# A change to a kernel

A Trainium2 kernel in Tile. Each change is traced through the code before it is run; then its result is given, and at the end why.

## The inputs

From the reference program:

~~~python
D_MODEL = 1024
BATCH = 1
SEQ = 1024
DEPTH = 1
HEAD_DIM = 64
N_ATTN_HEADS = 16
D_ATTN = N_ATTN_HEADS * HEAD_DIM
N_RWKV_HEADS = D_MODEL // HEAD_DIM
D_RWKV = N_RWKV_HEADS * HEAD_DIM
ROPE_DIM = HEAD_DIM // 4
ROPE_THETA = 500000.0
DILATED_GROUPS = ((128, 1), (512, 4), (2048, 16))
BLOCK = 128
DECAY_LORA = 64
ICLR_LORA = 64
GATE_LORA = 128
D_FF = -(-8 * D_MODEL // (3 * 256)) * 256
RMS_EPS = 1e-6
GN_EPS = 64e-5
N_BRANCHES = 2
D_SHIFTED = 3 * D_RWKV + DECAY_LORA + ICLR_LORA + GATE_LORA
D_IN_PROJ = 3 * D_ATTN + D_SHIFTED + N_BRANCHES * D_MODEL
kernel_name = "hybrid_dilated_attn_rwkv7_block"
_drawn_inputs = setup_inputs
def setup_inputs(seed: int = 0) -> dict:
    key = jax.random.key(seed)
    ks = jax.random.split(key, 22)
    f32 = jnp.float32
    L = DEPTH
    def nrm(k, shape, scale):
        return jax.random.normal(k, shape, f32) * scale
    return {
        "x": nrm(ks[0], (BATCH, SEQ, D_MODEL), 1.0),
        "norm_mix_g": 1.0 + nrm(ks[1], (L, D_MODEL), 0.02),
        "w_in": nrm(ks[2], (L, D_MODEL, D_IN_PROJ), D_MODEL ** -0.5),
        "shift_mu": jax.random.uniform(ks[3], (L, D_SHIFTED), f32),
        "decay_w0": jax.random.uniform(ks[4], (L, D_RWKV), f32, -6.0, 1.0),
        "decay_w2": nrm(ks[5], (L, DECAY_LORA, D_RWKV), 0.1 * DECAY_LORA ** -0.5),
        "iclr_a0": nrm(ks[6], (L, D_RWKV), 0.1),
        "iclr_a2": nrm(ks[7], (L, ICLR_LORA, D_RWKV), 0.1 * ICLR_LORA ** -0.5),
        "gate_g2": nrm(ks[8], (L, GATE_LORA, D_RWKV), GATE_LORA ** -0.5),
        "k_k": 0.85 + nrm(ks[9], (L, D_RWKV), 0.02),
        "k_a": 1.0 + nrm(ks[10], (L, D_RWKV), 0.02),
        "r_k": nrm(ks[11], (L, N_RWKV_HEADS, HEAD_DIM), 0.1),
        "ln_x_w": 1.0 + nrm(ks[12], (L, D_RWKV), 0.02),
        "ln_x_b": nrm(ks[13], (L, D_RWKV), 0.02),
        "proj_attn": nrm(ks[14], (L, D_ATTN, D_MODEL), D_ATTN ** -0.5),
        "proj_rwkv": nrm(ks[15], (L, D_RWKV, D_MODEL), D_RWKV ** -0.5),
        "w_out": nrm(ks[16], (L, D_MODEL, D_MODEL), D_MODEL ** -0.5),
        "norm_ffn_g": 1.0 + nrm(ks[17], (L, D_MODEL), 0.02),
        "ffn_w_gate": nrm(ks[18], (L, D_MODEL, D_FF), D_MODEL ** -0.5),
        "ffn_w_up": nrm(ks[19], (L, D_MODEL, D_FF), D_MODEL ** -0.5),
        "ffn_w_down": nrm(ks[20], (L, D_FF, D_MODEL), D_FF ** -0.5),
        "norm_final_g": 1.0 + nrm(ks[21], (D_MODEL,), 0.02),
    }
def setup_inputs(seed=0):
    import zlib
    import numpy as np
    out = dict(_drawn_inputs(seed))
    spreads = {}
    factors = {'norm_mix_g': 4.18,
     'decay_w2': 64.0,
     'iclr_a0': 4.132,
     'iclr_a2': 4.331,
     'k_k': 200.0,
     'k_a': 8.0,
     'ln_x_w': 200.0,
     'ln_x_b': 200.0,
     'norm_ffn_g': 31.512,
     'norm_final_g': 20.729}
    for name, (base, spread) in spreads.items():
        noise = np.random.default_rng([zlib.crc32(name.encode()), seed]).standard_normal(out[name].shape)
        drawn = base * np.exp(spread * noise) if base else spread * noise
        out[name] = __import__('jax').numpy.asarray(drawn.astype(out[name].dtype))
    for name, factor in factors.items():
        out[name] = (out[name] * factor).astype(out[name].dtype)
    return out
~~~

## The kernel

This version passes the check below. Parts that the changes do not touch are left out, as marked.

~~~python
from contextlib import ExitStack
import numpy as np
import concourse.bass as bass
import concourse.tile as tile
from concourse import mybir
from concourse.masks import make_identity
F32 = mybir.dt.float32
F32R = mybir.dt.float32r
BF16 = mybir.dt.bfloat16
AF = mybir.ActivationFunctionType
ALU = mybir.AluOpType
PSUM = bass.MemoryType.PSUM
P = 128
S = 1024
DM = 1024
KT = DM // P
NH = 16
HD = 64
NPAIR = NH // 2
HALF = 512
NF = 2816 // P
L = 64
NCH = HALF // L
NEG = -1.0e30
UNITS = ((0, 0), (1, 0), (0, 1), (1, 1))
LAG = 2
SOFT = 24 + 4 * LAG + 16
EG = 1.0
S0 = 0.3
# ... lines 30 to 36 stand in the diff
    half = 8
    inv = np.float32(500000.0) ** (-np.arange(half, dtype=np.float32) * np.float32(2.0 / 16))
    ang = np.arange(S, dtype=np.float32)[:, None] * inv.astype(np.float32)[None, :]
    cos, sin = np.cos(ang).astype(np.float32).T, np.sin(ang).astype(np.float32).T
    rc = np.ones((P, S), np.float32)
    rs = np.zeros((P, S), np.float32)
    for h in range(2):
        o = h * HD
        rc[o : o + 8] = cos
        rc[o + 8 : o + 16] = cos
        rs[o : o + 8] = -sin
        rs[o + 8 : o + 16] = sin
    d = 7 * P + np.arange(P)[:, None] - np.arange(S)[None, :]
# ... lines 50 to 70 left out
VECS = [
    ("norm_mix_g", 0, 8), ("shift_mu", 8, 26), ("decay_w0", 34, 8), ("iclr_a0", 42, 8),
    ("k_k", 50, 8), ("k_a", 58, 8), ("r_k", 66, 8), ("ln_x_w", 74, 8), ("ln_x_b", 82, 8),
# ... lines 74 to 77 left out
def chain_of(gens):
    for g in gens:
        yield from g
def mixed(*jobs):
    live = [[g, (e - s) / n, s + 0.5 * (e - s) / n] for g, n, s, e in jobs]
    while live:
# ... lines 84 to 90 left out
        yield j[0]
def run(*jobs, first_only=False):
    n = jobs[0][1]
    for g in mixed(*jobs):
        if g is jobs[0][0]:
            n -= 1
            if first_only and n == 0:
                return
class K:
    def __init__(self, ctx, tc, a):
# ... lines 101 to 104 left out
        self.dram = pool("dram", 1, space=bass.MemoryType.DRAM)
        self.hp = pool("h", 1)
        self.psg_ctx = ExitStack()
        self.psg = self.psg_ctx.enter_context(tc.tile_pool(name="psg", bufs=2, space=PSUM, reuse_waits="tile"))
    def setup(self, n0):
        nc, a = self.nc, self.a
        self.xt = [n0.tile([P, DM], F32, tag="xt", name=f"xt{i}", bufs=8) for i in range(8)]
        for i in range(4):
            nc.sync.dma_start(self.xt[i], a["x"][0, i * P : (i + 1) * P, :])
# ... lines 114 to 120 left out
        self.oka = self.const.tile([P, 8], F32, name="oka")
        nc.scalar.preload_act_table_set("sqrt_and_others")
        for names, eng in ((VECS[:1], nc.sync), (VECS[1:], nc.gpsimd)):
            rows = self.wp.tile([P, P], F32, tag="wraw", name=f"rows{len(names)}", bufs=3)
            nc.vector.memset(rows, 0.0)
            for n, o, c in names:
                src = a[n].rearrange("l (c p) -> (l c) p", p=P) if n != "r_k" else a[n].rearrange(
                    "l (c x) d -> (l c) (x d)", x=2)
                eng.dma_start(rows[o : o + c, :], src)
# ... lines 130 to 133 left out
        self.w_lora = self.weights(a["w_in"][0][:, C_LORA : C_LORA + P], "lora")
        for i in range(4, 8):
            nc.sync.dma_start(self.xt[i], a["x"][0, i * P : (i + 1) * P, :])
        mu = self.vec[:, 8:34]
        nc.vector.tensor_scalar(out=self.omu, in0=mu, scalar1=-1.0, scalar2=1.0, op0=ALU.mult, op1=ALU.add)
        ka = self.vec[:, V0["k_a"] : V0["k_a"] + 8]
        nc.vector.tensor_scalar(out=self.oka, in0=ka, scalar1=-1.0, scalar2=1.0, op0=ALU.mult, op1=ALU.add)
    def v(self, name, i):
        o = V0[name] + i
        return self.vec[:, o : o + 1]
    def rstd(self, pool, src, name):
        nc = self.nc
        junk = pool.tile([P, DM], F32, tag="nj", name=f"nj_{name}", bufs=1)
        st = pool.tile([P, 2], F32, tag="nst", name=f"nst_{name}", bufs=4)
        nc.scalar.activation(junk, src, AF.Square, accum_out=st[:, 0:1])
        nc.scalar.activation(st[:, 0:1], st[:, 0:1], AF.Sqrt, bias=self.eps[:, 0:1], scale=1.0 / DM)
# ... lines 150 to 153 left out
    def to_features(self, xs, dst, half, gname, psum):
        nc = self.nc
        hi, lo = dst
        for f in range(KT):
            pt = psum.tile([P, HALF], F32, tag="tr", name=f"trf_{gname}_{half}_{f}")
            for j in range(4):
                nc.tensor.transpose(pt[:, j * P : (j + 1) * P], xs[j][:, f * P : (f + 1) * P], self.ident)
# ... lines 161 to 164 left out
    def weights(self, src, name, lo_eng=None, pools=None):
        nc = self.nc
        src = src.rearrange("(k p) m -> p k m", p=P)
# ... lines 168 to 185 left out
    def gemm_steps(self, w, act, half, name, psum=None):
        nc = self.nc
        hi, lo = act[half]
        pg = (psum or self.psg).tile([P, HALF], F32, tag="g", name=f"pg_{name}_{half}")
# ... lines 190 to 198 left out
    def first_norm(self):
        nc, tc = self.nc, self.tc
        self.h = []
        with tc.tile_pool(name="n0", bufs=1) as pool, tc.tile_pool(name="n0p", bufs=3, space=PSUM) as ps:
            self.setup(pool)
            for half in range(2):
                xs = []
                for j in range(4):
                    i = half * 4 + j
                    xt = self.xt[i]
# ... lines 209 to 213 left out
    def attention(self, oa, fill, ob, pb):
        nc, tc, a = self.nc, self.tc, self.a
        with ExitStack() as ctx:
# ... lines 217 to 230 left out
            for pr in range(NPAIR):
                if pr + 1 < NPAIR:
                    ms = fill.get(pr, ())
# ... lines 234 to 239 left out
    def attn_gemm(self, pr):
        nc, sb, ps, h = self.nc, self.sb, self.ps, self.h
# ... lines 242 to 247 left out
                pt = ps.tile([P, HALF], F32, tag="pt", name=f"ptv{pr}_{u}", bufs=2)
# ... lines 249 to 256 left out
        for u in range(2):
            pg = yield from self.later(self.gemm_steps(w, h, u, f"v{pr}"), put)
# ... lines 259 to 263 left out
    def later(self, g, f):
# ... lines 265 to 272 left out
    def attn_qk(self, pr, kind, off):
        nc, sb, h, stk = self.nc, self.sb, self.h, self.stk
        w_in = self.a["w_in"][0]
        w = self.weights(w_in[:, off + pr * P : off + (pr + 1) * P], f"{kind}{pr}", nc.gpsimd)
        for u in range(2):
            nm = f"{kind}{pr}_{u}"
            cs = slice(u * HALF, (u + 1) * HALF)
            pg = yield from self.gemm_steps(w, h, u, nm)
# ... lines 281 to 292 left out
            for hh in range(2):
# ... lines 294 to 300 left out
                if kind == "q":
                    s2 = sb.tile([P, HALF], F32R, tag=f"sx{hh}", name=f"sx_{nm}_{hh}", bufs=3)
# ... lines 303 to 307 left out
    def attn_scores(self, pr, g, hh):
        nc, sb, ps, nbias, stk = self.nc, self.sb, self.ps, self.nbias, self.stk
        nm = f"{pr}_{g}_{hh}"
        probs = self.probs[pr, g, hh] = []
        for j in range(4):
# ... lines 313 to 319 left out
            for b in range(g + 1):
                n = min(HALF, nk - b * HALF)
                sc = ps.tile([P, HALF], F32, tag="sc", name=f"sc{nm}_{j}_{b}", bufs=3)
                kk = stk[pr, "k", hh, b][:, :n]
# ... lines 324 to 326 left out
                nc.vector.tensor_tensor_reduce(
                    out=pb[:, b * HALF : b * HALF + n], in0=sc[:, :n], in1=nbias[:, bo : bo + n],
                    scale=1.0, scalar=(3.0e38 if last is None else last), op0=ALU.add, op1=ALU.min,
# ... lines 330 to 339 left out
    def attn_values(self, pr, g, hh, oa):
        nc, sb, ps = self.nc, self.sb, self.ps
        nm = f"{pr}_{g}_{hh}"
        probs, vt = self.probs[pr, g, hh], self.vt[pr]
        if hh == 0:
            self.ob[g] = sb.tile([P, HALF], F32, tag="ob", name=f"ob{pr}_{g}", bufs=2)
        ob = self.ob[g]
# ... lines 347 to 349 left out
        for kb in range(nkb + LAG):
            if kb < nkb:
                j0 = max(0, kb - 4 * g)
                c0 = j0 * P
                pt = ps.tile([P, HALF], F32, tag="pt", name=f"pt{nm}_{kb}", bufs=2)
# ... lines 355 to 358 left out
                nc.scalar.copy(ph[:, c0:], pt[:, c0:])
# ... lines 360 to 366 left out
            yield
        A = hh * HD
        nc.scalar.copy(ob[A : A + HD], po[HD:P])
        nc.vector.tensor_tensor(out=ob[A : A + HD], in0=po[0:HD], in1=ob[A : A + HD], op=ALU.add)
        if hh == 1:
            nc.sync.dma_start(oa[pr * P : (pr + 1) * P, g * HALF : (g + 1) * HALF], ob)
    def attn_soft(self, pr, oa):
        for i, (g, hh) in enumerate(UNITS):
# ... lines 375 to 377 left out
            elif pr + 1 < NPAIR:
# ... lines 379 to 381 left out
            jobs = [(self.attn_values(pr, g, hh, oa), nv, 0.0, 1.0)]
            if nxt:
                jobs.append((nxt, 4, s0, e0))
            yield from mixed(*jobs)
    def shifted(self, sb, pg, i, u, prev, tag, nm, bufs):
        nc = self.nc
        tmp = self.wp.tile([P, HALF + 1], F32, tag="sh", name=f"sh_{nm}", bufs=2)
        if u == 0:
            nc.vector.memset(tmp[:, 0:1], 0.0)
        else:
            nc.vector.tensor_copy(tmp[:, 0:1], prev[:, HALF : HALF + 1])
        nc.scalar.activation(tmp[:, 1:], pg, AF.Copy, scale=self.v("shift_mu", i))
        xm = sb.tile([P, HALF], F32, tag=tag, name=f"xm_{nm}", bufs=bufs)
        nc.vector.scalar_tensor_tensor(out=xm, in0=pg, scalar=self.omu[:, i : i + 1], in1=tmp[:, 0:HALF],
                                       op0=ALU.mult, op1=ALU.add)
        return xm, tmp
    def lora(self, sd, ad, gd):
        nc, a, h, sb = self.nc, self.a, self.h, self.rb
        w_in = a["w_in"][0]
        R = (slice(0, HD), slice(HD, P))
        w2, g2 = (sb.tile([P, DM], F32, tag="uv", name=n, bufs=2) for n in ("w2", "g2"))
# ... lines 403 to 405 left out
        whh = sb.tile([P, 2, DM], F32R, tag="ab", name="whh", bufs=2)
        wll = sb.tile([P, DM], F32R, tag="bk", name="wll", bufs=1)
        ghi, glo = (sb.tile([P, DM], F32R, tag="bkt", name=n, bufs=2) for n in ("ghi", "glo"))
        for i, A in enumerate(R):
            for B in R:
                nc.scalar.copy(whh[B, i, :], w2[A])
            nc.vector.tensor_tensor(out=wll[A], in0=w2[A], in1=whh[A, i, :], op=ALU.subtract)
        nc.scalar.copy(ghi, g2)
        nc.vector.tensor_tensor(out=glo, in0=g2, in1=ghi, op=ALU.subtract)
        la, gl = [], []
        for dst, nm, c0, i, tag in ((la, "lora", C_LORA, 24, "rk"), (gl, "glo", C_GLO, 25, "tt")):
            w = self.w_lora if dst is la else self.weights(w_in[:, c0 : c0 + P], nm)
            prev = None
            for u in range(2):
                pg = yield from self.gemm_steps(w, h, u, nm)
                xm, prev = self.shifted(sb, pg, i, u, prev, tag, f"{nm}{u}", 2)
                x2 = sb.tile([P, 2, HALF], F32R, tag=("aab" if dst is la else "sv"), name=f"{nm}x{u}", bufs=2)
                if dst is la:
                    nc.scalar.activation(xm[R[0]], xm[R[0]], AF.Tanh)
                    for j, (A, B) in enumerate((R, R[::-1])):
                        nc.scalar.copy(x2[A, j, :], xm[A])
                        nc.vector.tensor_tensor(out=x2[B, j, :], in0=xm[A], in1=x2[A, j, :], op=ALU.subtract)
                else:
                    nc.scalar.activation(xm, xm, AF.Sigmoid)
                    nc.scalar.copy(x2[:, 0, :], xm)
                    nc.vector.tensor_tensor(out=x2[:, 1, :], in0=xm, in1=x2[:, 0, :], op=ALU.subtract)
                dst.append(x2)
                yield
        n = 0
        for pr in range(NPAIR):
            ms = slice(pr * P, (pr + 1) * P)
            for u in range(2):
                cs = slice(u * HALF, (u + 1) * HALF)
                x, y = la[u], gl[u]
                for kind, dst, bias, parts in (
                    ("w", sd, "decay_w0", ((whh[:, 0, ms], x[:, 0, :]), (wll[R[0], ms], x[R[0], 0, :]))),
                    ("a", ad, "iclr_a0", ((whh[:, 1, ms], x[:, 1, :]), (wll[R[1], ms], x[R[1], 1, :]))),
                    ("g", gd, None, ((ghi[:, ms], y[:, 0, :]), (ghi[:, ms], y[:, 1, :]), (glo[:, ms], y[:, 0, :]))),
                ):
                    pg = self.rp.tile([P, HALF], F32, tag=("pm", "lv", "pm", "st")[n % 4], name=f"pl{kind}{pr}_{u}",
                                      bufs=2 - n % 2)
                    for i, (lhs, rhs) in enumerate(parts):
                        nc.tensor.matmul(pg, lhs, rhs, start=(i == 0), stop=(i == len(parts) - 1))
                    t = sb.tile([P, HALF], F32, tag=("am", "gg", "sy", "sg")[n % 4], name=f"lt{kind}{pr}_{u}", bufs=1)
                    if bias:
                        self.last_sigmoid = nc.scalar.activation(t, pg, AF.Sigmoid, bias=self.v(bias, pr))
                    else:
                        nc.vector.tensor_copy(t, pg)
                    nc.sync.dma_start(dst[ms, cs], t)
                    n += 1
                yield
    def rwkv(self, sd, ad, gd, ob, first, fill):
        nc, tc, a = self.nc, self.tc, self.a
        with ExitStack() as ctx:
            pool = lambda n, b, **k: ctx.enter_context(tc.tile_pool(name=n, bufs=b, reuse_waits="tile", **k))
            self.rc, self.rb = pool("rc", 1), pool("rb", 1)
            self.rp = pool("rp", 1, space=PSUM)
            self.gmask = self.rc.tile([P, P], F32, name="gmask")
            self.bones = self.rc.tile([P, P], F32R, name="bones")
            self.cent = self.rc.tile([P, P], F32, name="cent")
            self.reset = self.rc.tile([P, HALF], BF16, name="reset")
            self.off16 = self.rc.tile([P, L], F32, name="off16")
            nc.sync.dma_start(self.gmask, a["c_gmask"])
            nc.sync.dma_start(self.cent, a["c_bones"])
            nc.gpsimd.dma_start(self.reset, a["c_reset"])
            nc.sync.dma_start(self.off16, a["c_off16"])
            nc.vector.tensor_copy(self.bones, self.cent)
            nc.vector.scalar_tensor_tensor(out=self.cent, in0=self.cent, scalar=-1.0 / HD, in1=self.ident,
# ... lines 474 to 498 stand in the diff
                    jobs.append((self.rwkv_pre(n + 1), 11, 0.0, 1.0))
                if n + 2 < N:
                    jobs.append((self.rwkv_feat(n + 2, dd), 3, 0.4, 1.0))
                run(*jobs)
    def rwkv_gemm(self, pr, kinds):
        nc, a, sb = self.nc, self.a, self.rb
        h = self.h
        for kind in kinds:
            i0 = {"r": 0, "k": 8, "v": 16}[kind]
            c0 = C_SH + (i0 + pr) * P
            w = self.weights(a["w_in"][0][:, c0 : c0 + P], f"s{kind}{pr}", nc.gpsimd)
# ... lines 510 to 517 stand in the diff
        c0 = C_GA + m * P
        w = self.weights(self.a["w_in"][0][:, c0 : c0 + P], f"sg{m}", nc.gpsimd)
        for u in range(2):
            pg = yield from self.gemm_steps(w, self.h, u, f"sg{m}")
            t = self.wp.tile([P, HALF], F32, tag="sh", name=f"gt{m}_{u}", bufs=2)
            nc.scalar.copy(t, pg)
            nc.sync.dma_start(self.gates[m * P : (m + 1) * P, u * HALF : (u + 1) * HALF], t)
            yield
    def head_sums(self, src, nm):
        nc, sb = self.nc, self.rb
        hi = sb.tile([P, HALF], F32R, tag="hsh", name=f"hsh_{nm}", bufs=1)
        lo = sb.tile([P, HALF], F32R, tag="hsl", name=f"hsl_{nm}", bufs=1)
        nc.scalar.copy(hi, src)
        nc.vector.tensor_tensor(out=lo, in0=src, in1=hi, op=ALU.subtract)
        pss = self.rp.tile([P, HALF], F32, tag="st", name=f"pm{nm}", bufs=1)
        nc.tensor.matmul(pss, self.bones, hi, start=True, stop=False)
        nc.tensor.matmul(pss, self.bones, lo, start=False, stop=True)
        return pss
    def rsqrt(self, x, nm):
        nc, sb = self.nc, self.rb
        y = sb.tile([P, HALF], F32, tag="hsh", name=f"rq_{nm}", bufs=1)
        t = sb.tile([P, HALF], F32, tag="hsl", name=f"rt_{nm}", bufs=1)
        nc.scalar.activation(y, x, AF.Ln)
        nc.scalar.activation(y, y, AF.Exp, scale=-0.5)
# ... lines 542 to 564 stand in the diff
        A_.activation(pt[:, :, 1:], ch(sg), AF.Exp, scale=-DECAY)
# ... lines 566 to 602 stand in the diff
            STT(out=ab[A, :, hh, 0, :], in0=ch(kk)[A], scalar=-1.0, in1=pt[A, :, 0:L], op0=ALU.mult, op1=ALU.mult)
            TT(out=ab[A, :, hh, 1, :], in0=ch(r)[A], in1=pt[A, :, 1:], op=ALU.mult)
            TT(out=bk[A, :, hh, :], in0=ch(at)[A], in1=ch(pi)[A], op=ALU.mult)
            TT(out=bk[A, :, 1 - hh, :], in0=ch(k)[A], in1=ch(pi)[A], op=ALU.mult)
        yield
        aab = f("aab", 2, [P, NCH, 2, L])
        for q in range(2):
            q4 = slice(4 * q, 4 * q + 4)
            gs = [pm(f"g{q}{hh}", [P, 4, P]) for hh in range(2)]
            for j in range(4):
                for hh, A, _ in heads:
                    T_.matmul(gs[hh][:, j, :], bk[A, 4 * q + j].rearrange("p i t -> p (i t)"),
                              ab[A, 4 * q + j, hh].rearrange("p i t -> p (i t)"), start=True, stop=True)
            m4 = self.gmask.unsqueeze(1).broadcast_to([P, 4, P])
            for hh, A, B in heads:
                TT(out=aab[A, q4].rearrange("p j i t -> p j (i t)"), in0=gs[hh][A], in1=m4[A], op=ALU.mult)
                dst = ab[B, q4, hh].rearrange("p j i t -> p j (i t)")
                A_.copy(dst, gs[hh][B])
                nc.gpsimd.tensor_tensor(out=dst, in0=dst, in1=m4[B], op=ALU.mult)
        yield
        d1 = self.dram.tile([NCH, 65 * P], F32, tag="d1", name=f"d1_{nm}", bufs=2)
        d2 = self.dram.tile([2, L, 16, 16], F32, tag="d2", name=f"d2_{nm}", bufs=2)
        for hh, A, _ in heads:
            o = hh * 65 * L
            nc.sync.dma_start(d1[:, o : o + L * L].rearrange("c (s t) -> s c t", t=L), aab[A, :, 0, :])
        a16 = f("a16", 1, [L, 16, 16])
        diag = bass.AP(tensor=d1.tensor, offset=d1.offset, ap=[[65 * 16, L], [L, 16], [1, 16]])
        nc.sync.dma_start(a16, diag)
# ... lines 631 to 641 stand in the diff
        for par, src in ((0, H0), (1, H1)):
            for hh, _, B in heads:
                A_.copy(sv[B, par::2, hh, :], pv[src, :, hh, :])
                A_.copy(uv[B, par::2, hh, :], pv[src, :, hh, :])
        bkt = f("bkt", 2, [P, NCH, P])
        for b in range(2):
            pk = pm(f"bk{b}", [P, 4, P])
            for x in range(4):
                T_.transpose(pk[:, x, :], bk[:, 4 * b + x].rearrange("p i t -> p (i t)"), self.ident)
# ... lines 651 to 657 stand in the diff
        tp, tm = f("t16", 1, [L, 2, 16, 16]), f("t16m", 1, [L, 16, 16])
        t16 = tp[:, 0]
        nc.gpsimd.memset(t16, 0.0)
        nc.gpsimd.memset(t16.rearrange("p i j -> p (i j)")[:, ::17], 1.0)
        for j in range(15):
            n_, m_ = 15 - j, j + 1
            TT(out=tm[:, :n_, :m_], in0=a16[:, j, j + 1 :].unsqueeze(2).broadcast_to([L, n_, m_]),
               in1=t16[:, j : j + 1, :m_].broadcast_to([L, n_, m_]), op=ALU.mult)
            TT(out=t16[:, j + 1 :, :m_], in0=t16[:, j + 1 :, :m_], in1=tm[:, :n_, :m_], op=ALU.add)
        V.tensor_copy(tp[:, 1], t16.rearrange("p i j -> p j i"))
        nc.sync.dma_start(d2.rearrange("t x i j -> x t (i j)"), tp.rearrange("x t i j -> x t (i j)"))
        td, tdt = f("td", 1, [P, NCH, 4, 16]), f("tdt", 1, [P, NCH, 4, 16])
        for i, (dst, eng) in enumerate(((td, nc.gpsimd), (tdt, nc.vector))):
            cmp_ = f(f"cmp{i}", 1, [P, NCH, 16])
            nc.sync.dma_start(cmp_, d2[i].rearrange("(c x) i j -> (x i) c j", c=NCH))
            eng.tensor_tensor(out=dst, in0=cmp_.unsqueeze(2).broadcast_to([P, NCH, 4, 16]),
                              in1=self.blk16.unsqueeze(1).unsqueeze(3).broadcast_to([P, NCH, 4, 16]), op=ALU.mult)
        td, tdt = (t.rearrange("p c b j -> p c (b j)") for t in (td, tdt))
        yield
        am = f("am", 1, [P, NCH, L])
        nc.gpsimd.tensor_tensor(out=am, in0=aab[:, :, 0, :],
                                in1=self.off16.unsqueeze(1).broadcast_to([P, NCH, L]), op=ALU.mult)
        wt = am
        tt = f("tt", 2, [P, NCH, L])
        pw = lv("w", [P, NCH, L])
        for c in range(NCH):
            for hh, A, _ in heads:
# ... lines 685 to 691 stand in the diff
            for hh in range(2):
                R = Q[2 * hh]
                T_.matmul(pw[R, c, :], tdt[R, c, 0:32], wt[R, c, 0:32], start=True, stop=True)
        for hh in range(2):
            R = Q[2 * hh]
            TT(out=ta[R], in0=pw[R], in1=td[R, :, 0:32], op=ALU.add)
        pw = lv("tt", [P, NCH, L])
        for c in range(NCH):
            for hh, A, _ in heads:
                T_.matmul(pw[A, c, :], wt[A, c, :], tdt[A, c, :], start=True, stop=True)
        TT(out=tt, in0=pw, in1=tdt, op=ALU.add)
        yield
        w2 = f("w2", 1, [P, NCH, 32])
        pw = lv("w2", [P, NCH, 32])
        for c in range(NCH):
            for hh in range(2):
                R, R1 = Q[2 * hh], Q[2 * hh + 1]
                T_.matmul(pw[R1, c, :], aab[R, c, 0, 32:64], ta[R, c, :], start=True, stop=True)
        for hh in range(2):
            A_.copy(w2[Q[2 * hh + 1]], pw[Q[2 * hh + 1]])
        pw = lv("t2", [P, NCH, 32])
        for c in range(NCH):
            for hh in range(2):
                R, R1 = Q[2 * hh], Q[2 * hh + 1]
                T_.matmul(pw[R, c, :], w2[R1, c, :], tt[R1, c, 32:64], start=True, stop=True)
        for hh in range(2):
            A_.copy(tt[Q[2 * hh], :, 32:64], pw[Q[2 * hh]])
        self.unit[n] = dict(ab=ab, aab=aab, tt=tt, sv=sv, uv=uv, bkt=bkt, rk=rk, pt=pt)
# ... lines 720 to 767 stand in the diff
        pvr = self.head_sums(sq, f"var_{nm}")
# ... lines 769 to 778 stand in the diff
        for u, (hi, lo) in enumerate(halves):
            for k in range(KT):
                pool, tag, b = bufs[n % len(bufs)]
                n += 1
                raw = pool.tile([P, HALF], F32, tag=tag, name=f"or{src.tensor.name}{u}_{k}", bufs=b)
                nc.sync.dma_start(raw, src[k * P : (k + 1) * P, u * HALF : (u + 1) * HALF])
                nc.scalar.copy(hi[:, k, :], raw)
                nc.vector.tensor_tensor(out=lo[:, k, :], in0=raw, in1=hi[:, k, :], op=ALU.subtract)
                if k % 2:
                    yield
    def proj_rwkv(self, ob, pb):
        nc = self.nc
        act = [self.act("ob", u) for u in range(2)]
        yield from self.load_act(ob, act, ((self.wp, "wraw", 3), (self.sb, "rt", 2)))
        for m in range(KT):
            ms = slice(m * P, (m + 1) * P)
            w = self.weights(self.a["proj_rwkv"][0][:, ms], f"pb{m}")
            for u in range(2):
                pg = yield from self.gemm_steps(w, act, u, f"pb{m}")
                t = self.wp.tile([P, HALF], F32, tag="sh", name=f"pbt{m}_{u}", bufs=2)
                nc.vector.tensor_copy(t, pg)
                nc.sync.dma_start(pb[ms, u * HALF : (u + 1) * HALF], t)
                yield
    def merge(self, x1, oa, pb, rest):
        nc, tc, a = self.nc, self.tc, self.a
        NQ = 4
        W = DM // NQ
        wq = []
        def w_quarter(pool, q):
            hi, lo = (pool.tile([P, KT, W], F32R, tag=x, name=f"wo{x}{q}") for x in ("woh", "wol"))
            for k in range(0, KT, 2):
                raw = self.wp.tile([P, 2, W], F32, tag="wraw", name=f"wor{q}_{k}", bufs=3)
                src = a["w_out"][0][k * P : (k + 2) * P, q * W : (q + 1) * W]
                nc.sync.dma_start(raw, src.rearrange("(k p) m -> p k m", p=P))
                nc.scalar.copy(hi[:, k : k + 2, :], raw)
# ... lines 814 to 818 left out
        with pool("woa", 1) as wa, pool("mgq", 2, space=PSUM) as ps:
            with pool("mg", 2) as sb, pool("oa", 1) as op:
                oact = [[op.tile([P, KT, HALF], F32R, name=f"oa{x}{u}") for x in ("hi", "lo")] for u in range(2)]
                for _ in chain_of([self.load_act(oa, oact, [(sb, x, 2) for x in ("sga", "sgb")]), rest]):
# ... lines 823 to 826 left out
                for m in range(KT):
                    ms = slice(m * P, (m + 1) * P)
# ... lines 829 to 833 left out
                    for u in range(2):
                        cs = slice(u * HALF, (u + 1) * HALF)
                        sa, sg = (sb.tile([P, HALF], F32, tag=x, name=f"{x}{m}_{u}") for x in ("sga", "sgb"))
                        t = self.wp.tile([P, HALF], F32, tag="sh", name=f"pbl{m}_{u}", bufs=2)
                        nc.sync.dma_start(t, pb[ms, cs])
                        nc.sync.dma_start(sg, self.gates[DM + m * P : DM + (m + 1) * P, cs])
                        nc.sync.dma_start(sa, self.gates[ms, cs])
                        nc.scalar.activation(sg, sg, AF.Sigmoid)
                        nc.scalar.activation(sa, sa, AF.Sigmoid)
                        nc.gpsimd.tensor_tensor(out=t, in0=t, in1=sg, op=ALU.mult)
                        pg = self.gemm(w, oact, u, f"pa{m}")
                        nc.vector.tensor_tensor(out=sa, in0=pg, in1=sa, op=ALU.mult)
                        nc.vector.tensor_tensor(out=sa, in0=sa, in1=t, op=ALU.add)
                        hi, lo = macts[u]
                        nc.scalar.copy(hi[:, m, :], sa)
                        nc.vector.tensor_tensor(out=lo[:, m, :], in0=sa, in1=hi[:, m, :], op=ALU.subtract)
            with pool("wob", NQ - 1) as wb:
                for q in range(1, NQ):
                    w_quarter(wb, q)
                for q, (whi, wlo) in enumerate(wq):
                    for i in range(8):
                        mhi, mlo = macts[i // 4]
                        ts_ = slice(i % 4 * P, (i % 4 + 1) * P)
                        pt = ps.tile([P, W], F32, tag="wo", name=f"wo{q}_{i}", bufs=3)
# ... lines 858 to 862 left out
                        dst = x1[:, i, q * W : (q + 1) * W]
                        nc.vector.tensor_tensor(out=dst, in0=pt, in1=dst, op=ALU.add)
    def second_norm(self, rp, x1):
        tc, nc = self.tc, self.nc
        acts, raws = [], {}
        with tc.tile_pool(name="n2", bufs=1, side="right", reuse_waits="tile") as pool, \
                tc.tile_pool(name="n2p", bufs=3, space=PSUM, reuse_waits="tile") as ps:
            for half in range(2):
                xs = []
                for j in range(4):
                    i = half * 4 + j
                    r = self.rstd(pool, x1[:, i, :], f"y{i}")
                    xt = pool.tile([P, DM], F32, tag="xt", name=f"yt{i}", bufs=5)
                    nc.vector.tensor_scalar(out=xt, in0=x1[:, i, :], scalar1=r, scalar2=None, op0=ALU.mult)
                    nc.gpsimd.dma_start(self.x1d[i * P : (i + 1) * P, :], x1[:, i, :])
                    xs.append(xt)
                hi, lo = self.act("h2", half)
                acts.append((hi, lo))
                for f in range(KT):
                    pt = ps.tile([P, HALF], F32, tag="tr", name=f"trf_norm_ffn_g_{half}_{f}")
                    for j in range(4):
                        nc.tensor.transpose(pt[:, j * P : (j + 1) * P], xs[j][:, f * P : (f + 1) * P], self.ident)
                    g = self.v("norm_ffn_g", f)
                    raw = rp[half][:, f % rp[half].shape[1], :]
                    if half == 0 or f < KT // 2:
                        nc.vector.tensor_scalar(out=raw, in0=pt, scalar1=g, scalar2=None, op0=ALU.mult)
                        nc.scalar.activation(hi[:, f, :], pt, AF.Copy, scale=g)
                        nc.vector.tensor_tensor(out=lo[:, f, :], in0=raw, in1=hi[:, f, :], op=ALU.subtract)
                        raws[half, f] = raw
                    else:
                        nc.scalar.activation(hi[:, f, :], pt, AF.Copy, scale=g)
                        nc.vector.scalar_tensor_tensor(out=lo[:, f, :], in0=pt, scalar=g, in1=hi[:, f, :],
                                                       op0=ALU.mult, op1=ALU.subtract)
        return acts, raws
    def second_sums(self, xp, sp4, s3, acts, raws, ss):
# ... lines 898 to 903 left out
        for k in range(H):
            a11, a12, a21 = raws[0, k], raws[0, k + H], raws[1, k]
            s1, s2 = ss[:, k % 2 * 2, :], ss[:, k % 2 * 2 + 1, :]
# ... lines 907 to 915 left out
    def split(self, src, hi, lo, eng=None):
# ... lines 917 to 919 left out
    def ffn(self, xp, x1, out):
        nc, tc, a = self.nc, self.tc, self.a
        V, T_ = nc.vector, nc.tensor
# ... lines 923 to 928 left out
        PRODS = (("A11", "B11", 0), ("S2", "T2", 1), ("A12", "B21", 0), ("S3", "T3", 1), ("S1", "T1", 0),
                 ("A22", "T4", 1), ("S4", "B22", 0))
        TI = {"T1": 0, "T3": 1, "T4": 2, "T2": 3}
        wdn = a["ffn_w_down"][0]
        def down_raw(p, j, home):
# ... lines 934 to 937 left out
            if wn in TI:
                src = td[j][TI[wn]]
            else:
                r0, c0 = 2 * j + (wn[1] == "2"), int(wn[2] == "2")
                src = wdn[r0 * P : (r0 + 1) * P, c0 * HALF : (c0 + 1) * HALF]
# ... lines 943 to 945 left out
        with ExitStack() as ctx:
# ... lines 947 to 955 left out
            ps = ctx.enter_context(pool("ffq", 6, space=PSUM))
            ft = lambda tag, nm, bufs: sb.tile([P, HALF], F32, tag=tag, name=nm, bufs=bufs)
            def finish(j, f):
                s1, s2, s3, s4 = (ft("fs", f"fs{x}_{j}", 4) for x in "1234")
# ... lines 960 to 967 left out
            def down_sums(j):
                w = sw.tile([P, 2, 2, HALF], F32, tag="wr", name=f"wd{j}", bufs=4)
                src = a["ffn_w_down"][0][2 * j * P : (2 * j + 2) * P, :]
# ... lines 971 to 978 left out
            def load(j):
                r = {}
                for kind, name in (("g", "ffn_w_gate"), ("u", "ffn_w_up")):
                    t = r[kind] = sw.tile([P, KT, 2, P], F32, tag="wr", name=f"w{kind}{j}", bufs=4)
                    src = a[name][0][:, 2 * j * P : (2 * j + 2) * P]
# ... lines 984 to 988 left out
            for x in range(2):
# ... lines 990 to 992 left out
                for u in range(2):
                    t = f[f"A{u + 1}{x + 1}"] = ft("gf", f"gf0_{x}_{u}", 6)
                    pg = self.gemm(wg, acts, u, f"fg{x}")
                    nc.scalar.activation(t, pg, AF.Silu)
                    pu = self.gemm(wu, acts, u, f"fu{x}")
# ... lines 998 to 1014 left out
            ORDER = (("A11", "B11", "a"), ("S2", "T2", "b"), ("A12", "B21", "a"), ("S3", "T3", "c"), ("S1", "T1", "d"),
# ... lines 1016 to 1019 left out
            def prep(j, p, kind):
# ... lines 1021 to 1042 left out
                src = {"B11": b11, "B21": b21, "B22": b22, "T1": t1, "T2": t2, "T3": b12, "T4": t2}[ORDER[p][1]]
# ... lines 1044 to 1047 left out
            def products(j, p, kind):
# ... lines 1049 to 1051 left out
                first = p in (0, 1, 3, 4)
# ... lines 1053 to 1056 left out
                for k in range(H):
                    for lw, rx in ((whi, ahi), (whi, alo), (wlo, ahi)):
                        T_.matmul(pm, lw[:, k, :], rx[:, k, :], start=(first and n == 0), stop=(n == 3 * H - 1),
                                  skip_group_check=True)
                        n += 1
                return pm
            def evacuate(j, p, kind, pm):
# ... lines 1064 to 1083 left out
                else:
                    dst, add, name = {4: ("u3", "u3", "A22"), 5: ("c21", "u2", "A21"), 6: ("u2", "u2", "A12")}[p]
# ... lines 1086 to 1103 left out
        with ExitStack() as ctx:
            up = ctx.enter_context(pool("fu", 1))
            sb = ctx.enter_context(pool("fw", 1))
            ps = ctx.enter_context(pool("fo", 8, space=PSUM))
# ... lines 1108 to 1168 left out
            for s in range(-LEAD, len(seq)):
# ... lines 1170 to 1180 left out
                b, first = PRODS[p][2], p in (0, 1, 3, 4)
# ... lines 1182 to 1194 left out
def block(ctx, tc, a, out):
    k = K(ctx, tc, a)
    d = {n: k.dram.tile([DM, S], F32, name=n) for n in ("oa", "ob", "pb", "sd", "ad", "gd")}
    k.gates = k.dram.tile([2 * DM, S], F32, name="gates")
# ... lines 1199 to 1227 left out
~~~

## The check

Each version is built for the chip and then run in the instruction-level simulator with its race detector on. The run must end, and the outputs must be finite and agree with the reference within bounds. A version can fail by a data race, a semaphore race, a deadlock, NaN or inf, wrong values, a read of memory that it has not written, or a refusal by the build. The simulator fills memory that was never written with NaN and refuses most reads of bytes that still belong to an earlier tile. Tile gives a tile its slot at its first write; tiles of one tag take their slots in the order in which the code first writes them, while other ready work may be reordered; a deadlock over slots is found when the kernel is built.

## Change 1, to the kernel above

~~~diff
--- before.py
+++ after.py
@@ -30,7 +30,7 @@
 S1 = 0.7
 SE = 0.6
 PB = (4, 4)
-GATES = ((0, 1, 2), {1: (3,), 3: (4,), 5: (5,), 7: (6,), 9: (7,), 11: (8,), 13: (9,), 14: (10, 11), 15: (12, 13, 14)}, {7: (15,)})
+GATES = ((), {0: (0,), 2: (1,), 4: (2,), 6: (3,), 8: (4,), 10: (5,), 12: (6, 7), 13: (8, 9), 14: (10, 11), 15: (12, 13, 14)}, {7: (15,)})
 DECAY = float(np.exp(np.float64(-0.5)))
 C_K, C_V, C_SH, C_LORA, C_GLO, C_GA, C_GB = 1024, 2048, 3072, 6144, 6272, 6400, 7424
 def host_constants():
@@ -474,25 +474,26 @@
                                            op0=ALU.mult, op1=ALU.add)
             self.blk16 = self.rc.tile([P, 4], F32, name="blk16")
             nc.sync.dma_start(self.blk16, a["c_blk16"])
-            self.xm, self.svs, self.unit, self.feat = {}, {}, {}, {}
+            self.svs, self.unit, self.feat = {}, {}, {}
+            self.xd = {x: self.dram.tile([DM, S], F32, name=f"xd{x}") for x in "rkv"}
             dd = (sd, ad)
             N = 2 * NPAIR
             gates = lambda ms: [self.gate_gemm(m) for m in ms]
-            run((chain_of([self.lora(sd, ad, gd), self.rwkv_gemm(0, "krv")]), 1, 0.0, 1.0))
+            run((chain_of([self.lora(sd, ad, gd), self.rwkv_gemm(0, "k"), self.rwkv_gemm(1, "k")]), 1, 0.0, 1.0))
             with tc.issue_after(self.last_sigmoid.ins):
                 pre = nc.scalar.preload_act_table_set("natural_log_exp_and_others")
             with tc.issue_after(pre.ins):
-                run((chain_of([self.rwkv_feat(0, dd), self.rwkv_pre(0)]), 14, 0.0, 1.0), (self.rwkv_feat(1, dd), 3, 0.5, 1.0),
-                    (chain_of(gates(first)), 9 * len(first), 0.0, 1.0))
+                run((chain_of([self.rwkv_feat(0, dd), self.rwkv_pre(0)]), 14, 0.4, 1.0), (self.rwkv_feat(1, dd), 3, 0.7, 1.0),
+                    (chain_of([self.rwkv_gemm(0, "rv"), self.rwkv_gemm(1, "rv"), *gates(first)]), 36 + 9 * len(first), 0.0, 1.0))
+            later = [(q, x) for q in range(2, NPAIR) for x in "krv"]
             for n in range(N):
-                pr, u = n // 2, n % 2
                 ms = fill.get(n, ())
-                f = gates(ms)
-                nf = 9 * len(ms)
-                if pr + 1 < NPAIR:
-                    f.insert(0, self.rwkv_gemm(pr + 1, "v" if u else "kr"))
-                    nf += 9 if u else 18
-                jobs = [(self.rwkv_chain(n, gd, ob), 26, 0.0, 1.0)]
+                k = 1 + n % 2
+                f = [self.rwkv_gemm(*x) for x in later[:k]]
+                later = later[k:]
+                f += gates(ms)
+                nf = 9 * len(f)
+                jobs = [(self.rwkv_chain(n, gd, ob), 15, 0.0, 1.0)]
                 if f:
                     jobs.append((chain_of(f), nf, 0.0, 1.0 if nf > 9 else 0.6))
                 if n + 1 < N:
@@ -510,8 +511,8 @@
             prev = None
             for u in range(2):
                 pg = yield from self.gemm_steps(w, h, u, f"s{kind}{pr}")
-                self.xm[kind, pr, u], prev = self.shifted(sb, pg, i0 + pr, u, prev, f"xm{kind}", f"{kind}{pr}_{u}",
-                                                          3 if kind == "k" else 2)
+                xm, prev = self.shifted(sb, pg, i0 + pr, u, prev, "xs", f"{kind}{pr}_{u}", 1)
+                nc.sync.dma_start(self.xd[kind][pr * P : (pr + 1) * P, u * HALF : (u + 1) * HALF], xm)
                 yield
     def gate_gemm(self, m):
         nc = self.nc
@@ -542,23 +543,32 @@
         nc.scalar.activation(t, y, AF.Square)
         nc.vector.scalar_tensor_tensor(out=t, in0=x, scalar=-0.5, in1=t, op0=ALU.mult, op1=ALU.mult)
         nc.vector.scalar_tensor_tensor(out=x, in0=t, scalar=1.5, in1=y, op0=ALU.add, op1=ALU.mult)
+    def block_of(self, d, n):
+        pp, qd = n // 4, n % 4
+        W = HALF // 2
+        return d[2 * pp * P : (2 * pp + 2) * P, qd * W : (qd + 1) * W].rearrange("(x p) t -> p x t", x=2)
     def rwkv_feat(self, n, dd):
         nc, sb, ps = self.nc, self.rb, self.rp
         V, A_, T_ = nc.vector, nc.scalar, nc.tensor
-        pr, u = n // 2, n % 2
-        nm = f"{pr}_{u}"
-        ms, cs = slice(pr * P, (pr + 1) * P), slice(u * HALF, (u + 1) * HALF)
+        pp, qd = n // 4, n % 4
+        nm = f"{pp}_{qd}"
+        src = lambda d: self.block_of(d, n)
         f = lambda tag, bufs=1, shape=None: sb.tile(shape or [P, HALF], F32, tag=tag, name=f"{tag}_{nm}", bufs=bufs)
         pm = lambda n, shape=None: ps.tile(shape or [P, HALF], F32, tag="pm", name=f"pm{n}_{nm}", bufs=2)
         H0, H1 = slice(0, L), slice(L, P)
         heads = ((0, H0, H1), (1, H1, H0))
-        col = lambda n: self.v(n, pr)
+        col = lambda n, x: self.v(n, 2 * pp + x)
         ch = lambda t: t.rearrange("p (c t) -> p c t", t=L)
         TT, STT, TS = V.tensor_tensor, V.scalar_tensor_tensor, V.tensor_scalar
         sd, ad = dd
         sg, at = f("sg"), f("at", 2)
-        nc.sync.dma_start(sg, sd[ms, cs])
-        nc.sync.dma_start(at, ad[ms, cs])
+        xs = (slice(0, HALF // 2), slice(HALF // 2, HALF))
+        halves = lambda t: t.rearrange("p (x t) -> p x t", x=2)
+        nc.sync.dma_start(halves(sg), src(sd))
+        nc.sync.dma_start(halves(at), src(ad))
+        r, k, v = (f(f"xm{x}", b) for x, b in (("r", 2), ("k", 2), ("v", 2)))
+        for x, t in (("k", k), ("r", r), ("v", v)):
+            nc.sync.dma_start(halves(t), src(self.xd[x]))
         V.tensor_tensor_scan(sg, self.reset, sg, 0.0, op0=ALU.mult, op1=ALU.add)
         pt = f("pt", 3, [P, NCH, L + 1])
         V.memset(pt[:, :, 0:1], 1.0)
@@ -566,37 +576,39 @@
         pi = f("pi", 2)
         A_.activation(pi, sg, AF.Exp, scale=DECAY)
         yield
-        k = self.xm["k", pr, u]
         sq = f("sq")
-        A_.activation(sq, k, AF.Square, scale=col("k_k"))
+        for x, c in enumerate(xs):
+            A_.activation(sq[:, c], k[:, c], AF.Square, scale=col("k_k", x))
         pss = self.head_sums(sq, f"ss_{nm}")
         TS(out=sq, in0=pss, scalar1=1e-24, scalar2=None, op0=ALU.max)
         yield
         self.rsqrt(sq, f"ss_{nm}")
         kk = f("kk", 2)
-        STT(out=kk, in0=k, scalar=col("k_k"), in1=sq, op0=ALU.mult, op1=ALU.mult)
+        for x, c in enumerate(xs):
+            STT(out=kk[:, c], in0=k[:, c], scalar=col("k_k", x), in1=sq[:, c], op0=ALU.mult, op1=ALU.mult)
         ka = sq
-        A_.activation(ka, at, AF.Identity, scale=col("k_a"), bias=self.oka[:, pr : pr + 1])
+        for x, c in enumerate(xs):
+            A_.activation(ka[:, c], at[:, c], AF.Identity, scale=col("k_a", x),
+                          bias=self.oka[:, 2 * pp + x : 2 * pp + x + 1])
         TT(out=k, in0=k, in1=ka, op=ALU.mult)
         TT(out=at, in0=at, in1=kk, op=ALU.mult)
-        self.feat[n] = (pt, pi, kk, at)
+        self.feat[n] = (pt, pi, kk, at, r, k, v)
         yield
     def rwkv_pre(self, n):
         nc, sb, ps = self.nc, self.rb, self.rp
         V, A_, T_ = nc.vector, nc.scalar, nc.tensor
-        pr, u = n // 2, n % 2
-        nm = f"{pr}_{u}"
-        ms, cs = slice(pr * P, (pr + 1) * P), slice(u * HALF, (u + 1) * HALF)
+        pp, qd = n // 4, n % 4
+        nm = f"{pp}_{qd}"
+        src = lambda d: self.block_of(d, n)
         f = lambda tag, bufs=1, shape=None: sb.tile(shape or [P, HALF], F32, tag=tag, name=f"{tag}_{nm}", bufs=bufs)
         pm = lambda n, shape=None: ps.tile(shape or [P, HALF], F32, tag="pm", name=f"pm{n}_{nm}", bufs=2)
         H0, H1 = slice(0, L), slice(L, P)
         heads = ((0, H0, H1), (1, H1, H0))
-        col = lambda n: self.v(n, pr)
+        col = lambda n, x: self.v(n, 2 * pp + x)
         ch = lambda t: t.rearrange("p (c t) -> p c t", t=L)
         TT, STT, TS = V.tensor_tensor, V.scalar_tensor_tensor, V.tensor_scalar
         lv = lambda n, shape: ps.tile(shape, F32, tag="lv", name=f"lv{n}_{nm}", bufs=1)
-        r, k = (self.xm[x, pr, u] for x in "rk")
-        pt, pi, kk, at = self.feat[n]
+        pt, pi, kk, at, r, k, v = self.feat[n]
         ab = f("ab", 2, [P, NCH, 2, 2, L])
         bk = f("bk", 1, [P, NCH, 2, L])
         for hh, A, _ in heads:
@@ -631,11 +643,10 @@
         yield
         sv = sb.tile([P, NCH, 2, L], F32, tag="sv", name=f"sv_{nm}", bufs=2)
         self.svs[n] = sv
-        if u == 0:
-            nc.gpsimd.memset(sv[0:L, 0, 0, :], 0.0)
-            nc.gpsimd.memset(sv[L:P, 0, 1, :], 0.0)
+        if qd == 0:
+            nc.gpsimd.memset(sv[0:L, 0::4, 0, :], 0.0)
+            nc.gpsimd.memset(sv[L:P, 0::4, 1, :], 0.0)
         uv = f("uv", 2, [P, NCH, 2, L])
-        v = self.xm["v", pr, u]
         pv = pm("vt", [P, 4, 2, L])
         for q in range(4):
             T_.matmul(pv[:, q].rearrange("p h d -> p (h d)"), v[:, q * P : (q + 1) * P], self.cent, start=True, stop=True)
@@ -651,7 +662,9 @@
             A_.copy(bkt[:, 4 * b : 4 * b + 4, :], pk)
         yield
         rk = f("rk", 2)
-        STT(out=rk, in0=r, scalar=col("r_k"), in1=k, op0=ALU.mult, op1=ALU.mult)
+        for x in range(2):
+            c = slice(x * HALF // 2, (x + 1) * HALF // 2)
+            STT(out=rk[:, c], in0=r[:, c], scalar=col("r_k", x), in1=k[:, c], op0=ALU.mult, op1=ALU.mult)
         pb = self.head_sums(rk, f"bonus_{nm}")
         TT(out=rk, in0=pb, in1=v, op=ALU.mult)
         yield
@@ -685,7 +698,7 @@
                 T_.matmul(pw[A, c, :], am[A, c, :], td[A, c, :], start=True, stop=True)
         A_.copy(wt, pw)
         yield
-        ta = f("ta", 1, [P, NCH, 32])
+        ta = f("a16", 1, [P, NCH, 32])
         Q = [slice(32 * i, 32 * i + 32) for i in range(4)]
         pw = lv("ta", [P, NCH, 32])
         for c in range(NCH):
@@ -720,48 +733,61 @@
     def rwkv_chain(self, n, gd, ob):
         nc, sb, ps = self.nc, self.rb, self.rp
         V, A_, T_ = nc.vector, nc.scalar, nc.tensor
-        pr, u = n // 2, n % 2
-        nm = f"{pr}_{u}"
-        ms, cs = slice(pr * P, (pr + 1) * P), slice(u * HALF, (u + 1) * HALF)
+        pp, qd = n // 4, n % 4
+        nm = f"{pp}_{qd}"
+        src = lambda d: self.block_of(d, n)
         f = lambda tag, bufs=1, shape=None: sb.tile(shape or [P, HALF], F32, tag=tag, name=f"{tag}_{nm}", bufs=bufs)
         pm = lambda n, shape=None: ps.tile(shape or [P, HALF], F32, tag="pm", name=f"pm{n}_{nm}", bufs=2)
         H0, H1 = slice(0, L), slice(L, P)
         heads = ((0, H0, H1), (1, H1, H0))
-        col = lambda n: self.v(n, pr)
+        col = lambda n, x: self.v(n, 2 * pp + x)
         TT, STT, TS = V.tensor_tensor, V.scalar_tensor_tensor, V.tensor_scalar
         ab, aab, tt, sv, uv, bkt, rk, pt = (self.unit[n][x] for x in "ab aab tt sv uv bkt rk pt".split())
         gt = f("gg")
-        nc.sync.dma_start(gt, gd[ms, cs])
+        nc.sync.dma_start(gt.rearrange("p (x t) -> p x t", x=2), src(gd))
         py = ps.tile([P, HALF], F32, tag="py", name=f"py_{nm}", bufs=1)
-        cp = lambda n: ps.tile([P, HALF], F32, tag="ch", name=f"ch{n}_{nm}", bufs=1)
-        for c in range(NCH):
+        cp = lambda n: ps.tile([P, 2, L], F32, tag="ch", name=f"ch{n}_{nm}", bufs=1)
+        NC = NCH // 2
+        for c in range(NC):
+            both = [(x, x * NC + c) for x in range(2)]
             px = cp(f"x{c}")
-            for hh, A, _ in heads:
-                T_.matmul(px[A, 0:L], ab[:, c, hh, 0, :], sv[:, c, hh, :], start=True, stop=True)
-            xt = f("xt", 2, [P, L])
-            A_.copy(xt, px[:, 0:L])
+            for x, cx in both:
+                for hh, A, _ in heads:
+                    T_.matmul(px[A, x, :], ab[:, cx, hh, 0, :], sv[:, cx, hh, :], start=True, stop=True)
+            xt = f("xt", 1, [P, 2, L])
+            A_.copy(xt, px)
             yield
             pu = cp(f"u{c}")
-            for hh, A, _ in heads:
-                T_.matmul(pu[A, 0:L], tt[A, c, :], xt[A], start=True, stop=True)
-            V.tensor_copy(uv[H0, c, 0, :], pu[H0, 0:L])
-            A_.copy(uv[H1, c, 1, :], pu[H1, 0:L])
+            for x, cx in both:
+                for hh, A, _ in heads:
+                    T_.matmul(pu[A, x, :], tt[A, cx, :], xt[A, x, :], start=True, stop=True)
+            V.tensor_copy(uv[H0, c::NC, 0, :], pu[H0])
+            A_.copy(uv[H1, c::NC, 1, :], pu[H1])
             yield
-            if not (u == 1 and c == NCH - 1):
-                nsv, ncx = (sv, c + 1) if c < NCH - 1 else (self.svs[n + 1], 0)
-                s2 = f("s2", 1, [P, L])
+            if not (qd == 3 and c == NC - 1):
+                s2 = f("s2", 1, [P, 2, L])
                 for hh, A, _ in heads:
-                    A_.activation(s2[A], sv[A, c, hh, :], AF.Copy, scale=pt[A, c, L : L + 1])
+                    nc.gpsimd.tensor_tensor(out=s2[A], in0=sv[A, c::NC, hh, :],
+                                            in1=pt[A, c::NC, L : L + 1].broadcast_to([L, 2, L]), op=ALU.mult)
                 pd = cp(f"d{c}")
+                for x, cx in both:
+                    for hh, A, _ in heads:
+                        T_.matmul(pd[A, x, :], bkt[:, cx, A], uv[:, cx, hh, :], start=True, stop=True)
+                for x, cx in both:
+                    nsv, ncx = (sv, cx + 1) if c < NC - 1 else (self.svs[n + 1], x * NC)
+                    for hh, A, _ in heads:
+                        STT(out=nsv[A, ncx, hh, :], in0=pd[A, x, :], scalar=pt[A, cx, L : L + 1], in1=s2[A, x, :],
+                            op0=ALU.mult, op1=ALU.add)
+                yield
+        for part in range(2):
+            for c in range(NCH):
                 for hh, A, _ in heads:
-                    T_.matmul(pd[A, 0:L], bkt[:, c, A], uv[:, c, hh, :], start=True, stop=True)
-                for hh, A, _ in heads:
-                    STT(out=nsv[A, ncx, hh, :], in0=pd[A, 0:L], scalar=pt[A, c, L : L + 1], in1=s2[A],
-                        op0=ALU.mult, op1=ALU.add)
-            for hh, A, _ in heads:
-                y = py[A, c * L : c * L + L]
-                T_.matmul(y, sv[:, c, hh, :], ab[:, c, hh, 1, :], start=True, stop=False)
-                T_.matmul(y, uv[A, c, hh, :], aab[A, c, 1, :], start=False, stop=True)
+                    y = py[A, c * L : c * L + L]
+                    if part == 0:
+                        T_.matmul(y, sv[:, c, hh, :], ab[:, c, hh, 1, :], start=(c == 0), stop=False, skip_group_check=True)
+                    else:
+                        T_.matmul(y, uv[A, c, hh, :], aab[A, c, 1, :], start=False, stop=(c == NCH - 1),
+                                  skip_group_check=True)
             yield
         sq = f("sy")
         A_.activation(sq, py, AF.Square)
@@ -769,10 +795,12 @@
         A_.activation(sq, pvr, AF.Identity, scale=1.0 / HD, bias=self.eps[:, 1:2])
         self.rsqrt(sq, f"var_{nm}")
         TT(out=sq, in0=py, in1=sq, op=ALU.mult)
-        A_.activation(sq, sq, AF.Identity, scale=col("ln_x_w"), bias=col("ln_x_b"))
+        for x in range(2):
+            c = slice(x * HALF // 2, (x + 1) * HALF // 2)
+            A_.activation(sq[:, c], sq[:, c], AF.Identity, scale=col("ln_x_w", x), bias=col("ln_x_b", x))
         TT(out=sq, in0=sq, in1=rk, op=ALU.add)
         TT(out=sq, in0=sq, in1=gt, op=ALU.mult)
-        nc.sync.dma_start(ob[ms, cs], sq)
+        nc.sync.dma_start(src(ob), sq.rearrange("p (x t) -> p x t", x=2))
     def load_act(self, src, halves, bufs):
         nc = self.nc
         n = 0
~~~

### Trace

1. The diff, hunk by hunk.
 - `GATES`: no gate runs in the opening; gates move into `fill`.
 - `rwkv` driver: `self.xm` goes. DRAM tiles `xdr`, `xdk`, `xdv` of [1024, 1024] come. The opening runs "k" for pairs 0 and 1. "rv" of both pairs runs beside `rwkv_feat(0)`. `later` hands out the other pairs, 1 or 2 kinds per n.
 - `rwkv_gemm`: the result goes to tag `xs` (1 buffer) and by DMA to `xd`.
 - `block_of` and `rwkv_feat`: a unit becomes two pairs by 256 tokens; r, k, v are loaded from `xd` into tags `xmr`, `xmk`, `xmv` (2 each).
 - `rwkv_pre`: r, k, v come from `feat`; the state memset covers chunks 0 and 4; `rk` is built in halves; `ta` takes tag `a16`.
 - `rwkv_chain`: two chunk streams x = 0, 1 with NC = 4; `px`, `pu`, `pd` are [P, 2, L]; `s2` moves to GpSimd; `py` accumulates after the loop; the output is stored through `block_of`.

2. Indices of `block_of`. For n = 0: pp = 0, qd = 0, so `d[0:256, 0:256]` viewed as [128, 2, 256]. For n = 5: pp = 1, qd = 1, so rows 256:512, columns 256:512. For n = 15: rows 768:1024, columns 768:1024. Columns 0:256 of the SBUF tile hold pair 2pp, columns 256:512 hold pair 2pp+1. The SBUF side splits only the free dimension, so partitions still come from dim 0. Constants follow with `col(..., x)` at 2pp + x. Shapes agree.

3. State chain. `both = [(0, c), (1, 4 + c)]`. At c = 0 it uses chunks 0 and 4, at c = 3 chunks 3 and 7. For qd == 0, `sv[0:L, 0::4, 0, :]` zeroes chunks 0 and 4, the two starts. At c = 0..2 the successor is cx + 1. At c = 3 it is `self.svs[n + 1]`, chunk 0 or 4. At qd = 3 the step is skipped, which is right because n + 1 begins other pairs. Does `svs[n + 1]` exist by then? The chain's twelfth step stands at 11.5/15 = 0.77, while `sv` is made about a third into `rwkv_pre(n + 1)`. The names are in order.

4. The move of `s2` to GpSimd. `in0=sv[A, c::NC, hh, :]` is [64, 2, 64] in SBUF, and `pt[A, c::NC, L : L + 1]` broadcasts to the same shape. No operand is PSUM, so the Trainium skill's ban on GpSimd touching PSUM is kept. The following `STT` reads `pd` as its only PSUM tensor, with `s2` in SBUF.

5. Can the new `py` groups lose a sum? Part 0 sets `start` only at c = 0, once for H0 and once for H1. The Trainium skill's PSUM page has the start clear a 2 KiB bank in the quadrants written: 0 and 1 for the first head, 2 and 3 for the second. Chunks 1 to 7 find clear bits and overwrite; part 1 adds everywhere. `py` is one full bank, and no later start falls in it before the read. This closes.

6. Buffers of `xmr`, `xmk`, `xmv`. In trip n, `rwkv_feat(n + 2)` needs a slot while `rwkv_pre(n + 1)` still reads its own. Unit n's copies had their last use in `rwkv_pre(n)`, one trip earlier. Two slots suffice. `a16` is last read in the 15-step loop before `ta` is written; the Tile slot wait orders that reuse.

7. Who writes `xd` before each load? Every `rwkv_feat(n)` issues, before its first yield, `nc.sync.dma_start(halves(t), src(self.xd[x]))` for k, r and v, covering both pairs 2pp and 2pp + 1. The writer is `rwkv_gemm(pr, kinds)`, which covers one pair's 128 rows. A unit therefore needs two pairs complete in program order.

8. Opening run. "k" of pairs 0 and 1 is finished earlier. "rv" is ordered pair 0 then pair 1 over a nominal 36 steps. The chain of `rwkv_feat(0)` and `rwkv_pre(0)` has 14 steps from 0.4, so its first position is 0.4 + 0.5·0.6/14 = 0.421. The GEMM job is then near step 15 of 36, inside pair 0's "v". Pair 1's r and v at columns 0:256 come later on that count. The body of `mixed` and the yields of `gemm_steps` are partly left out, so this place alone rests on the nominal count of 9 per kind.

9. The steady loop needs no such count. `later` is (2,k), (2,r), (2,v), (3,k), (3,r), (3,v), (4,k), and so on, and `k = 1 + n % 2`.
 - n = 0 takes (2,k). Feat(2) reads pairs 0 and 1.
 - n = 1 takes (2,r), (2,v). Feat(3) reads pairs 0 and 1.
 - n = 2 takes (3,k) only. Feat(4) runs in this trip, with pp = 1: rows 256:512, pairs 2 and 3, for k, r and v.
 - n = 3 takes (3,r), (3,v).
So feat(4) loads rows 384:512 of `xdr` and `xdv` one whole `run` before the generators writing those rows exist. `run` for n = 2 exhausts feat(4), whose three steps finish at 1.0 of that trip, before n = 3 begins.

10. Could Tile's ordering save this? Tile tracks dependencies in traced order. The load precedes the store in the trace, so a later store is made to wait for the load, never the reverse. No other line writes `self.xd`; `self.dram.tile` only allocates, and the stores of pair 0 to `xdr`/`xdv` leave rows 384:512 untouched.

11. A later trip. Feat(8) runs at n = 6 and needs pairs 4 and 5, which end at the twelfth entry. Trips 0 to 5 issue 1+2+1+2+1+2 = 9 and trip 6 one more, so ten entries: pair 5's r and v are missing again. Feat(12) at n = 10 needs all 18, but 15 + 1 are issued. The fault repeats per block, not by scheduling luck.

12. What the loaded bytes do. They are NaN fill. r enters `ab` and `rk`, v enters `pv` and the bonus, so NaN would reach `ob` if the run went on. The origin is a DRAM read ahead of its only writer, possible already at feat(0) and certain at feat(4). The indexing, PSUM groups and state hand-over close. The forecast is a failure by a read of never-written memory, with NaN spreading as the nearest alternative label.

Verdict before the run: it reads memory that it has not written, or goes out of bounds (chance of passing: 4 in 100).

### Result

The version produced NaN or inf.

~~~text
NonfiniteError: xdr_332 has 32768 nan elements, 50%
~~~

## Trying a fix

Steps 7 to 9 found it. A load from `xdr` covers 128 × 2 × 256 = 65536 elements; the 32768 NaN, 50%, are one missing pair's r. The message names no unit: feat(0) (pair 1) and feat(4) (pair 3) both fit, so both schedules need mending.

~~~diff
--- before.py
+++ after.py
@@ -480,11 +480,11 @@
             N = 2 * NPAIR
             gates = lambda ms: [self.gate_gemm(m) for m in ms]
-            run((chain_of([self.lora(sd, ad, gd), self.rwkv_gemm(0, "k"), self.rwkv_gemm(1, "k")]), 1, 0.0, 1.0))
+            run((chain_of([self.lora(sd, ad, gd), self.rwkv_gemm(0, "krv"), self.rwkv_gemm(1, "krv")]), 1, 0.0, 1.0))
             with tc.issue_after(self.last_sigmoid.ins):
                 pre = nc.scalar.preload_act_table_set("natural_log_exp_and_others")
             with tc.issue_after(pre.ins):
                 run((chain_of([self.rwkv_feat(0, dd), self.rwkv_pre(0)]), 14, 0.4, 1.0), (self.rwkv_feat(1, dd), 3, 0.7, 1.0),
-                    (chain_of([self.rwkv_gemm(0, "rv"), self.rwkv_gemm(1, "rv"), *gates(first)]), 36 + 9 * len(first), 0.0, 1.0))
-            later = [(q, x) for q in range(2, NPAIR) for x in "krv"]
+                    (chain_of([self.rwkv_gemm(2, "krv"), *gates(first)]), 27 + 9 * len(first), 0.0, 1.0))
+            later = [(q, x) for q in range(3, NPAIR) for x in "krv"]
             for n in range(N):
                 ms = fill.get(n, ())
~~~

Pairs 0 and 1 are stored before feat(0) is traced, and pair 2 in the opening. The 15 entries left go out 3 per two trips: 3 before n = 2, 9 before n = 6, 15 before n = 10, exactly what feat(4), feat(8) and feat(12) need. No tag or buffer count changes. The risk left is a second fault in the new chain or its slots, which the NaN read may have hidden; its printed lines close. Chance of passing: 86 in 100.

The patched version passed the check.

The run confirms the issue order: with pairs 0, 1 and 2 traced in the opening, no load meets unwritten rows (not run on a chip). It does not tell which unit the first message meant. The patch cures the fault. It gives up the overlap of feat(0) with "rv" of pairs 0 and 1, and puts pair 2 there instead. The two schedules were not run apart, so neither is proven alone.

## Why change 1 failed

The rule comes from the code: a load gets another job's rows only if the store precedes it in traced order. `rwkv_feat(n, dd)` loads two pairs of `xd` for r, k and v before its first yield, while `rwkv_gemm` stores one pair.

Before the change a unit used one pair, held in `self.xm`. r, k and v were looked up by key, so a missing tile would have stopped the build, and r and v were used only in `rwkv_pre`, one trip after feat. A DRAM tile gives no such stop.

On a chip the same program would load whatever HBM held, since the load comes first; the values would be wrong (not run).

The trace in hindsight. Steps 7 to 9 decided it: two pairs per load, one pair per store, and the trip-by-trip count of `later`. Step 7's "two pairs complete" is too strict: a unit's 256 columns lie inside one half `u` of 512, so only that half of both pairs must be stored before the load. The verdict stands, because no r or v of pair 3 had been issued at all when feat(4) was traced. The label of the forecast in step 12 missed, since the check reported the unwritten rows as NaN, which that step had named as the alternative.

Recounted: 0.4 + 0.5·0.6/14 = 0.421, times 36 gives 15.2, inside pair 0's "v"; at n = 2 six kinds are needed to cover pairs 2 and 3, and 1 + 2 + 1 = 4 had been issued; feat(8) sees ten of 12, feat(12) 16 of 18. In the patched version pair 2 is out of the loop, so the needs fall to 3, 9 and 15, and all are met one trip earlier.

Step 8 rested on the nominal 9 yields per kind and on the partly omitted `mixed`. The patched version does not lean on that count: an earlier `run` issues both pairs. The 50% fits feat(0) and feat(4) alike, so the result confirms the missing pair but does not by itself fix the unit.

To carry over. When a change passes data through DRAM and regroups the consumer over two producer units, list for the opening and for each trip which of the rows and columns it loads are already stored in traced order when the load is issued.
